# A change to a kernel

A Trainium2 kernel in raw Bass. Each change is traced through the code before it is run; then its result is given, and at the end why.

## The inputs

From the reference program:

~~~python
D_MODEL = 1024
BATCH = 1
SEQ = 256
DEPTH = 2
DEC_BATCH = 1
DEC_SEQ = 64
PAST_LEN = 512
CHUNK = 64
N_HEADS = 8
HEAD_DIM = 64
D_ATTN = N_HEADS * HEAD_DIM
IDX_HEADS = 8
IDX_DIM = 64
TOPK_MAX = 256
D_CONF = 512
CONF_WIDTH = 31
D_SC = 512
SC_WIDTH = 3
N_BRANCH = 3
D_BRANCH = 512
D_FF = 2816
N_EXPERTS = 8
TOP_K_EXPERTS = 2
D_FF_EXPERT = 1408
N_DENSE = (DEPTH + 1) // 2
N_MOE = DEPTH // 2
EPS = 1e-6
SPLIT_SIZES = (D_ATTN, HEAD_DIM, HEAD_DIM, IDX_HEADS * IDX_DIM, IDX_DIM, IDX_HEADS,
               2 * D_CONF, 3 * D_SC, N_BRANCH * D_MODEL)
D_IN = D_ATTN + 2 * HEAD_DIM + IDX_HEADS * IDX_DIM + IDX_DIM + IDX_HEADS + 2 * D_CONF + 3 * D_SC + N_BRANCH * D_MODEL
kernel_name = "streaming_hybrid_dsa_conformer_shortconv"
~~~

The reference program's inputs, by name, type and shape:

~~~text
x_prompt: float32 [1, 256, 1024]
x_sample: float32 [1, 64, 1024]
cache_k: float32 [2, 1, 512, 64]
cache_v: float32 [2, 1, 512, 64]
cache_idx_k: float32 [2, 1, 512, 64]
state_conv_conformer: float32 [2, 1, 30, 512]
state_conv_short: float32 [2, 1, 2, 512]
c_prompt: float32 [1, 1024]
c_sample: float32 [1, 1024]
w_ada: float32 [2, 1024, 6144]
b_ada: float32 [2, 6144]
g_norm_mix: float32 [2, 1024]
g_norm_ffn: float32 [2, 1024]
w_in: float32 [2, 1024, 6856]
w_dw_conf: float32 [2, 31, 512]
b_dw_conf: float32 [2, 512]
ln_conf_g: float32 [2, 512]
ln_conf_b: float32 [2, 512]
w_dw_short: float32 [2, 3, 512]
w_branch: float32 [2, 3, 512, 1024]
w_out: float32 [2, 1024, 1024]
w_ffn_in: float32 [1, 1024, 5632]
w_ffn_out: float32 [1, 2816, 1024]
w_router: float32 [1, 1024, 8]
b_router: float32 [1, 8]
w_exp_in: float32 [1, 8, 1024, 2816]
w_exp_out: float32 [1, 8, 1408, 1024]
g_final: float32 [1024]
~~~

## The kernel

This version passes the check below. Parts that the changes do not touch are left out, as marked.

~~~python
from contextlib import ExitStack
import numpy as np
import concourse.bass as bass
from concourse import mybir
F32 = mybir.dt.float32
F32R = mybir.dt.float32r
U32 = mybir.dt.uint32
I32 = mybir.dt.int32
ALU = mybir.AluOpType
ACT = mybir.ActivationFunctionType
AX = mybir.AxisListType.X
P = 128
D = 1024
DC = D // P
TP, TS = 256, 64
T = TP + TS
TW = T + TS
DEPTH = 2
# ... lines 19 to 21 left out
NH, HD = 8, 64
# ... lines 23 to 26 left out
BC = DB // P
CW, SW = 31, 3
DFF, DFE, NE = 2816, 1408, 8
FC, EC = DFF // P, DFE // P
# ... lines 31 to 48 left out
R_BADA, R_GMIX, R_GFFN, R_BDW, R_LNG, R_LNB, R_WSH, R_GFIN = 0, 48, 56, 64, 68, 72, 76, 88
NROWS = 96
SLOTS = 4
# ... lines 52 to 68 left out
NOUT = len(OUT_ROWS) - 1
NFFN = FC + 2 * NOUT
SPLIT = ([("glu", 0), ("glu", 1), ("qkv", 2), ("qkv", 4), ("qkv", 3), ("glu", 2), ("glu", 3), ("qkv", 5), ("qkv", 6)]
# ... lines 72 to 84 left out
ADA_AT_FFN = {1: (0, 10), 4: (0, 11), 7: (1, 0), 10: (1, 1), 13: (1, 2), 16: (1, 3), 19: (1, 4), 21: (1, 5)}
def plan():
    ring, pair, tmp, side = {}, {}, {}, {}
# ... lines 88 to 99 left out
    for l in range(DEPTH):
        for j in range(2):
            chunk("qkv", l, j)
            if j in ADA_AT_QKV[l]:
                ada(l, ADA_AT_QKV[l][j])
        for s, (stage, j) in enumerate(SPLIT[:NPROJ]):
            chunk(stage, l, j)
            if s in ADA_AT_SPLIT[l]:
                for h in range(2):
                    side[l, 2 * ADA_AT_SPLIT[l][s] + h] = len(side)
        for stage in ("short", "attn", "conf", "out"):
            for j in range(4):
# ... lines 112 to 118 stand in the diff
            for k in range(NFFN):
                if k < FC:
                    chunk("ffn", l, k)
                else:
                    ring["ffn", l, k] = n
                    n += 1
                if k in ADA_AT_FFN:
                    ada(*ADA_AT_FFN[k])
        else:
            for k in range(CPP):
                chunk("moe", l, k)
    return ring, pair, tmp, side
def build(nc, x_prompt, x_sample, cache_k, cache_v, cache_idx_k, state_conv_conformer, state_conv_short,
# ... lines 132 to 135 left out
    ring_no, pair_no, tmp_before, side_no = plan()
    with ExitStack() as ctx:
        def sb(name, shape, dt=F32):
            return ctx.enter_context(nc.sbuf_tensor(name, shape, dt))
        def sem(name):
            return ctx.enter_context(nc.semaphore(name))
        xT = sb("xT", [P, DC, T])
        tok = sb("tok", [P, 3 * D])
        loads = ctx.enter_context(ExitStack())
        ring = loads.enter_context(nc.sbuf_tensor("ring", [P, SLOTS, SLOT], F32))
        loads.close()
        ring_lo = sb("ring_lo", [P, SLOTS, SLOT], F32R)
# ... lines 148 to 151 left out
        tmp = early.enter_context(nc.sbuf_tensor("tmp", [P, 2, 2, T], F32))
# ... lines 153 to 157 left out
        rstd = sb("rstd", [P, T])
# ... lines 159 to 162 left out
        mods = sb("mods", [P, DEPTH, 48, 2])
        gain = sb("gain", [P, DEPTH, 2, DC, 2])
# ... lines 165 to 181 left out
        def mb(name, shape, dt=F32):
            return mixer.enter_context(nc.sbuf_tensor(name, shape, dt))
        loads = ctx.enter_context(ExitStack())
        hT = loads.enter_context(nc.sbuf_tensor("hT", [P, DC, T], F32))
# ... lines 186 to 209 left out
        h_hi = dense.enter_context(nc.sbuf_tensor("h_hi", [P, DC, T], F32R))
        h_lo = dense.enter_context(nc.sbuf_tensor("h_lo", [P, DC, T], F32R))
# ... lines 212 to 216 left out
        def eb(name, shape, dt=F32):
            return experts.enter_context(nc.sbuf_tensor(name, shape, dt))
# ... lines 219 to 267 left out
        def we_raw(k):
            u = k % MSLOTS
            return ring[:, u, :] if u < SLOTS else more[:, u - SLOTS, :]
        def we_lo(k):
            u = k % MSLOTS
            return ring_lo[:, u, :] if u < SLOTS else more_lo[:, u - SLOTS, :]
# ... lines 274 to 287 left out
        def ada_rows(l, k):
            buf = side[:, side_no[l, k] % SIDES, :] if (l, k) in side_no else ring[:, ring_no["ada", l, k] % SLOTS, :]
# ... lines 290 to 294 left out
        mmp = ctx.enter_context(nc.psum_tensor("mmp", [P, 4, 512], F32))
        lg = ctx.enter_context(nc.psum_tensor("lg", [P, 1024], F32))
        px = ctx.enter_context(nc.psum_tensor("px", [P, 512], F32))
        py = ctx.enter_context(nc.psum_tensor("py", [P, 512], F32))
        consts_ready = sem("consts_ready")
        w_full = [sem(f"w_full{i}") for i in range(SLOTS)]
        side_full = [sem(f"side_full{i}") for i in range(SIDES)]
        ada_done = sem("ada_done")
        e_full = [sem(f"e_full{i}") for i in range(MSLOTS)]
        chunk_done = sem("chunk_done")
        slot_free = [sem(f"slot_free{i}") for i in range(SLOTS)]
# ... lines 306 to 311 stand in the diff
        hT_lo_ready = sem("hT_lo_ready")
        half_done = sem("half_done")
        merged_hi_ready = sem("merged_hi_ready")
        merged_lo_ready = sem("merged_lo_ready")
        xg_split = sem("xg_split")
        hidT_split = sem("hidT_split")
        pair_evac = sem("pair_evac")
        tmp_ready = sem("tmp_ready")
        tmp_free = sem("tmp_free")
        c_loaded = sem("c_loaded")
# ... lines 322 to 331 left out
        x_ready = sem("x_ready")
# ... lines 333 to 335 left out
        xn_step = sem("xn_step")
        xn_ready = sem("xn_ready")
        h_ready = sem("h_ready")
# ... lines 339 to 413 left out
        def slot_view(slot, k, n):
            return ring[:, slot, 0:k * n].rearrange("p (k n) -> p k n", k=k)
# ... lines 416 to 447 left out
        def _(sp):
            def load(n, parts, it=None, fills=1):
                if it is not None:
                    sp.wait_ge(slot_free[n % SLOTS], it * fills + n // SLOTS)
                elif n >= SLOTS:
                    sp.wait_ge(slot_free[n % SLOTS], n // SLOTS)
                assert len(parts) == 2
                for dst, src in parts:
                    sp.dma_start(dst, src).then_inc(w_full[n % SLOTS], 16)
            def halves(v, src, k):
                return [(v[:, 0:k // 2], src[:, 0:k // 2]), (v[:, k // 2:k], src[:, k // 2:k])]
            def cols(n, src, c0, k=DC, width=2 * P):
# ... lines 460 to 491 left out
            for l in range(DEPTH):
# ... lines 493 to 543 left out
                else:
# ... lines 545 to 562 left out
                    for k in range(CPP):
                        if k < SLOTS:
                            sp.wait_ge(slot_free[k], (n0 - 1 - k) // SLOTS + 1)
                        elif k < MSLOTS:
                            sp.wait_ge(x_ready, DC // 2 * (2 * l + 2))
                        else:
                            sp.wait_ge(chunk_done, n0 + k - MSLOTS + 1)
# ... lines 570 to 575 left out
                    def pass_loads(p, is_last):
# ... lines 577 to 579 left out
                        for k in range(CPP):
                            sp.wait_ge(chunk_done, p * CPP + (n0 + k - MSLOTS + 1))
# ... lines 582 to 589 left out
        def _(pool):
# ... lines 591 to 603 left out
            for l in range(DEPTH):
                pool.wait_ge(cache_copied, 7)
                if l > 0:
                    pool.wait_ge(x_ready, DC // 2 * (2 * l + 1))
# ... lines 608 to 612 left out
                for stage, buf, op, os in (("glu", u_conf, UC_P, UC_S), ("cxs", u_short, US_P, US_S)):
                    for j in range(BC):
                        t = tmp_before[stage, l] + j
                        pool.wait_ge(tmp_ready, t + 1)
# ... lines 617 to 620 left out
                        nc.gpsimd.sem_inc(tmp_free, 1)
# ... lines 622 to 632 left out
            nc.gpsimd.sem_inc(y_free, 1)
            with pool.Fori(0, last) as p:
                pool.wait_ge(y_saved, p * 16 + 16)
                nc.gpsimd.sem_inc(y_free, 1)
            pool.wait_ge(xg_stored, 16 * 6)
            for c, (dst, landed) in enumerate(((x_tok, early_rows), (y_late, late_rows))):
                if c == 1:
                    pool.wait_ge(y_saved, last * 16 + 16)
                    nc.gpsimd.sem_inc(y_free, 1)
# ... lines 642 to 645 left out
        def _(pe):
# ... lines 647 to 650 left out
            def w_wait(n, it=None):
                if it is None:
                    pe.wait_ge(w_full[n % SLOTS], 32 * (n // SLOTS + 1))
                else:
                    pe.wait_ge(w_full[n % SLOTS], it * 32 + 32 * (n // SLOTS + 1))
            def pair_wait(q):
                if q >= 2:
                    pe.wait_ge(pair_evac, q - 1)
            def pair_chunk(stage, l, j, rhs, k=DC, blocks=((0, P), (P, P)), each=None, width=2 * P):
                n, q = ring_no[stage, l, j], pair_no[stage, l, j]
                w_wait(n)
                pair_wait(q)
                v = slot_view(n % SLOTS, k, width)
                for b, (c0, m) in enumerate(blocks):
                    for i in range(k):
                        if each is not None and b == 0:
                            each(i)
                        ins = nc.tensor.matmul(mmp[0:m, 2 * (q % 2) + b, 0:T], v[:, i, c0:c0 + m], rhs(i),
                                               start=(i == 0), stop=(i == k - 1))
                ins.then_inc(chunk_done, 1)
            def three(out, w_hi, w_lo, x_hi, x_lo, is_first, is_last):
                nc.tensor.matmul(out, w_hi, x_hi, start=is_first, stop=False)
                nc.tensor.matmul(out, w_hi, x_lo, start=False, stop=False)
                return nc.tensor.matmul(out, w_lo, x_hi, start=False, stop=is_last)
            def split_chunk(l, s, between, x_lo):
# ... lines 676 to 678 left out
                pair_wait(q)
                for r in range(2):
# ... lines 681 to 683 left out
                    hi, lo = [x.rearrange("p (k n) -> p k n", k=4)
# ... lines 685 to 695 left out
                    ins.then_inc((half_done, chunk_done)[r], 1)
            def ada_pair(l, m):
                g = ADA_PAIRS * l + m
                if g >= ADA_PAIRS + ADA_AHEAD:
                    pe.wait_ge(mods_added, g)
                elif g >= ADA_LATE:
                    pe.wait_ge(mods_added, g - 1)
                elif g >= ADA_FIRST:
                    pe.wait_ge(mods_added, g)
                elif g >= 3:
                    pe.wait_ge(mods_added, g - 2)
                sums = ada_sums(l, m)
                for h in range(2):
                    beside = (l, 2 * m + h) in side_no
                    if beside:
                        n = side_no[l, 2 * m + h]
                        pe.wait_ge(side_full[n % SIDES], 32 * (n // SIDES + 1))
                    else:
                        w_wait(ring_no["ada", l, 2 * m + h])
                    v = ada_rows(l, 2 * m + h)
                    for i in range(4):
                        for b in range(4):
                            ins = nc.tensor.matmul(sums[32 * b:32 * b + 32, :], c32[:, 4 * h + i, :],
                                                   v[:, i, P * b:P * (b + 1)], start=(h == 0 and i == 0),
                                                   stop=(h == 1 and i == 3))
                    ins.then_inc(ada_done if beside else chunk_done, 1)
# ... lines 722 to 732 left out
            def h_rhs(i):
                return hT[:, i, :]
            def h_each(k):
                return lambda i: pe.wait_ge(h_ready, DC * k + i + 1)
            batch = [0]
            def pro(trs):
# ... lines 739 to 742 left out
                for out, in_, k in trs(mmp[:, b % 4, :]):
# ... lines 744 to 777 left out
                                                      hraw[0:SH, l, 1, j * P:(j + 1) * P], ident[0:SH, 0:SH])
                    ins.then_inc(cache_tr, 1)
            pe.wait_ge(c_ready, 1)
            ada_pair(0, 0)
            norm_sums(0)
            for m in range(1, ADA_FIRST):
                ada_pair(0, m)
                ada_turn(0, m - 1)
            ada_turn(0, ADA_FIRST - 1)
            for l in range(DEPTH):
# ... lines 788 to 795 stand in the diff
                    if l == 0:
                        pe.wait_ge(cache_copied, 7)
                    pe.wait_ge(pair_evac, pair_no["qkv", l, 4] + 1)
                    for t in range(3):
                        bank = (lg[:, 0:512], lg[:, 512:1024], px)[t]
                        for dst, src, k in ((0, kT, P), (P, ikT, P), (2 * P, viwT, HD + NH)):
                            ins = nc.tensor.transpose(bank[:, dst:dst + k], src[0:k, t * P:(t + 1) * P],
                                                      ident[0:k, 0:k])
                        ins.then_inc(kv_tr, 1)
                def score_head(h):
                    s = slice(HD * (h % 2), HD * (h % 2) + HD)
# ... lines 807 to 811 left out
                    nc.tensor.matmul(py[:, P:P + TP], q[:, P:TP], ikT[s, 0:TP], start=True, stop=True)
                    qs = q[:, TP:TP + 2 * TS]
# ... lines 814 to 816 left out
                def state_transposes():
# ... lines 818 to 820 left out
                    for s, (buf, c0, w) in enumerate(((u_conf, UC_P + TP - CH, CH), (u_conf, UC_S + TS - CH, CH),
                                                      (u_short, US_P + TP - SH, SH), (u_short, US_S + TS - SH, SH))):
# ... lines 823 to 826 left out
                def logits(u):
                    g = NUNITS * l + u
                    pe.wait_ge(lm_done, g) if g else None
                    if u < 8:
                        t, p, keys = u // 4, u % 4, P * (u // 4 + 1)
                        for h in range(2):
                            s = slice(HD * h, HD * h + HD)
                            ins = nc.tensor.matmul(lg[:, h * 512:h * 512 + keys], qT[s, p, t * P:(t + 1) * P],
                                                   kT[s, 0:keys], start=True, stop=True)
                    else:
                        for h in range(2):
                            s = slice(HD * h, HD * h + HD)
                            for a, b in ((0, PAST), (PAST, NKS)):
                                ins = nc.tensor.matmul(lg[s, a:b], qT[s, u - 8, TP:T], kTs[s, l, a:b],
# ... lines 841 to 882 left out
                for s in range(NPROJ):
# ... lines 884 to 903 left out
                    if s in ADA_AT_SPLIT[l]:
                        ada_pair(l, ADA_AT_SPLIT[l][s])
                    if s == S_STATE:
                        state_transposes()
                for j in range(4):
# ... lines 909 to 912 left out
                    pair_chunk("short", l, j, lambda i: shortT[:, i, :], BC)
                for j in range(4):
                    if j == 0:
                        pe.wait_ge(conv_ready, l + 1)
                        group(px[:, 0:TP], [(ones[:], conv[:, c, 0:TP]) for c in range(BC)])
                        group(px[:, TP:T], [(ones[:], conv[:, c, UC_S - CH:UC_S - CH + TS])
                                            for c in range(BC)]).then_inc(ln_sum, 1)
                        pe.wait_ge(attn_copied, NUNITS * (l + 1))
                    if j == 1:
                        pe.wait_ge(ln_sq, l + 1)
                        group(py[:, 0:T], [(ones[:], hT[:, BC + c, :]) for c in range(BC)]).then_inc(ln_ss, 1)
                    pair_chunk("attn", l, j, lambda i: attnT[:, i, :], BC)
                for j in range(4):
                    pair_chunk("conf", l, j, lambda i: confT[:, i, :], BC,
                               each=(lambda i: pe.wait_ge(conf_ready, BC * l + i + 1)) if j == 0 else None)
                for j in range(4):
                    split_chunk(l, NPROJ + j, lambda: None, merged_lo)
                    if j >= 1:
                        norm_sums(2 * l + 1, (2 * j - 2, 2 * j - 1))
                norm_sums(2 * l + 1, (DC - 2, DC - 1))
                if l % 2 == 0:
                    def split_weights(k, rows, width):
# ... lines 935 to 941 stand in the diff
                            for b in range(2):
# ... lines 943 to 950 stand in the diff
                            h, r = (k - FC) // NOUT, (k - FC) % NOUT
                            r0, r1 = OUT_ROWS[r], OUT_ROWS[r + 1]
                            if k == FC:
                                pe.wait_ge(pair_evac, pair_no["ffn", l, FC - 1] + 1)
                            if k == FC + NOUT:
                                pe.wait_ge(mods_added, ADA_PAIRS + ADA_AHEAD)
                            hi, lo = split_weights(k, r1 - r0, 4 * P)
                            if h == 0:
                                pe.wait_ge(hid_ready, r1)
                            for f in range(r0, r1):
                                for b in range(4):
                                    c = slice(b * P, (b + 1) * P)
                                    ins = three(out_bank(h, b), hi[:, f - r0, c], lo[:, f - r0, c], hid_hi[:, f, :],
                                                hid_lo[:, f, :], f == 0, f == FC - 1)
                        ins.then_inc(chunk_done, 1)
                        if k - 1 in ADA_AT_FFN:
                            ada_turn(*ADA_AT_FFN[k - 1])
                        if k in ADA_AT_FFN:
                            ada_pair(*ADA_AT_FFN[k])
                else:
                    for c in range(DC):
                        pe.wait_ge(h_ready, DC * (2 * l + 1) + c + 1)
                    pe.wait_ge(router_loaded, 32)
                    for t in range(3):
                        m = P if t < 2 else TS
                        ts = slice(t * P, t * P + m)
                        ins = group(px[0:m, t * NE:(t + 1) * NE],
                                    [(hT[:, c, ts], wr[:, c, :]) for c in range(DC)] + [(ones[0:1, 0:m], br[0:1, :])])
                    ins.then_inc(rt_done, 1)
                    for b in range(6):
# ... lines 981 to 984 left out
                        for j in range(4):
                            ins = nc.tensor.transpose(mmp[0:m, b % 4, j * P:(j + 1) * P],
                                                      hT[:, 4 * g + j, t * P:t * P + m], ident[:])
# ... lines 988 to 1006 left out
                    base = NFFN
# ... lines 1008 to 1015 left out
                    def run_pass(p, is_last):
# ... lines 1017 to 1020 left out
                        def three(bank, x_hi, x_lo, w_hi, w_lo, is_first, is_last):
                            nc.tensor.matmul(bank, x_hi, w_hi, start=is_first, stop=False)
                            nc.tensor.matmul(bank, x_hi, w_lo, start=False, stop=False)
                            return nc.tensor.matmul(bank, x_lo, w_hi, start=False, stop=is_last)
                        pe.wait_ge(xg_split, p + 1)
                        k = 0
                        for g, w in enumerate(GW):
                            for role in range(2):
# ... lines 1029 to 1034 left out
                                for r in range(0, DC, 4):
                                    hi, lo = weights(k, 4, w)
# ... lines 1037 to 1039 left out
                                    ins.then_inc(chunk_done, 1)
# ... lines 1041 to 1045 left out
                        for f0, f1 in zip(OUT_AT, OUT_AT[1:]):
                            hi, lo = weights(k, f1 - f0, D)
# ... lines 1048 to 1054 left out
                            ins.then_inc(chunk_done, 1)
# ... lines 1056 to 1075 left out
            pe.wait_ge(h_ready, DC * 5)
# ... lines 1077 to 1086 left out
        def _(act):
            copy = nc.scalar.copy
# ... lines 1089 to 1107 left out
            def ada_evac(l, m):
                g = ADA_PAIRS * l + m
                for h in range(2):
                    if (l, 2 * m + h) in side_no:
                        act.wait_ge(ada_done, side_no[l, 2 * m + h] + 1)
                    else:
                        chunk_wait(ring_no["ada", l, 2 * m + h])
                if g >= 2:
                    act.wait_ge(mod_tr, g - 1)
                copy(modrow[:, g % 2, :], ada_sums(l, m)).then_inc(mod_copied, 1)
            def mods_bias(l, m):
                act.wait_ge(mod_tr, ADA_PAIRS * l + m + 1)
                for b in range(4):
                    j = 4 * m + b
                    ins = nc.scalar.activation(mods[:, l, j, :], ada_turned(l, m)[:, 32 * b:32 * b + 2], ACT.Identity,
                                               bias=vec[:, l, R_BADA + j:R_BADA + j + 1])
                ins.then_inc(mods_added, 1)
            def square(k, j):
                act.wait_ge(x_ready, DC // 2 * k + j + 1)
                c = slice(2 * j, 2 * j + 2)
                nc.scalar.activation(sq(k)[:, c, :], xT[:, c, :], ACT.Square).then_inc(sq_ready, 1)
            def norm_std(k):
                act.wait_ge(sum_ready, k + 1)
                nc.scalar.activation(std[:], py[:, 0:T], ACT.Sqrt, scale=1.0 / D,
                                     bias=eps[:, 0:1]).then_inc(std_ready, 1)
            def norm_scale(k, gain_of, shift_of):
                for c in range(DC):
                    act.wait_ge(xn_ready, DC * k + c + 1)
                    b = shift_of(c)
                    nc.scalar.activation(hT[:, c, 0:TP], hT[:, c, 0:TP], ACT.Identity, scale=gain_of(c),
                                         bias=0.0 if b is None else b).then_inc(h_ready, 1)
            def norm(k, gain_of, shift_of, pairs=range(DC // 2)):
                for j in pairs:
                    square(k, j)
                norm_std(k)
                norm_scale(k, gain_of, shift_of)
            def chunk_wait(n, split=False):
                act.wait_ge(chunk_done, n + 1)
                if not split:
                    act.sem_inc(slot_free[n % SLOTS], 1)
# ... lines 1148 to 1151 left out
            def to_tmp(stage, l, j, f0, f1, t, split=False):
                chunk_wait(ring_no[stage, l, j], split)
                if t >= 2:
                    act.wait_ge(tmp_free, t - 1)
                nc.scalar.activation(tmp[:, t % 2, 0, :], pair(stage, l, j, 0), f0)
                nc.scalar.activation(tmp[:, t % 2, 1, :], pair(stage, l, j, 1), f1).then_inc(tmp_ready, 1)
                act.wait_ge(tmp_ready, t + 1)
                act.sem_inc(pair_evac, 1)
            for l in range(DEPTH):
                def gain_of(which):
                    return lambda c: gain[:, l, which, c, 0:1]
                def shift_of(which):
                    return lambda c: mods[:, l, 24 * which + c, 0:1]
# ... lines 1165 to 1178 left out
                for c in range(DC):
                    act.wait_ge(h_ready, DC * 2 * l + c + 1)
                    copy(hT_hi[:, c, :], hT[:, c, :]).then_inc(hT_hi_ready, 1)
                for j, (dst, dst_s) in enumerate(((kT, kTs), (ikT, ikTs))):
                    chunk_wait(ring_no["qkv", l, j])
                    copy(dst[:, 0:T], pair("qkv", l, j, 0))
                    copy(dst[:, T:TW], pair("qkv", l, j, 0)[:, TP:T])
                    copy(dst_s[:, l, PAST:NKS], pair("qkv", l, j, 0)[:, TP:T]).then_inc(pair_evac, 1)
                def mix_high(s, r):
                    n = ring_no[(SPLIT[s][0], l, SPLIT[s][1])]
                    act.wait_ge(w_full[n % SLOTS], 32 * (n // SLOTS + 1))
                    if s >= 2 and r == 0:
                        act.wait_ge(half_done, NSPLIT * l + s - 1)
                    if s >= 2 and r == 1:
                        act.wait_ge(chunk_done, ring_no[(SPLIT[s - 2][0], l, SPLIT[s - 2][1])] + 1)
                    copy(mix_hi(l, s, r), mix_rows(ring, l, s, r)).then_inc(mix_hi_ready, 1)
# ... lines 1195 to 1199 left out
                def kv_copies():
                    if l:
                        act.wait_ge(stored, 16 * 10 * l)
                    for t in range(3):
                        act.wait_ge(kv_tr, 3 * l + t + 1)
                        bank = (lg[:, 0:512], lg[:, 512:1024], px)[t]
                        copy(kvtok[:, t, :], bank[:, 0:328]).then_inc(kv_copied, 1)
# ... lines 1207 to 1211 left out
                def relu_head(h):
# ... lines 1213 to 1217 left out
                    nc.scalar.activation(rel[:, h % 2, P + TP:960], lg[:, 0:NKS], ACT.Relu,
                                         scale=HD ** -0.5).then_inc(rel_ready, 1)
                def evac(stage, j):
# ... lines 1221 to 1224 left out
                    chunk_wait(ring_no[stage, l, j])
# ... lines 1226 to 1240 left out
                    ins.then_inc(pair_evac, 1)
                def state_copies():
                    for s, (w, dst) in enumerate(((CH, pconf), (CH, sconf), (SH, pshort), (SH, sshort))):
                        act.wait_ge(st_tr, 4 * l + s + 1)
                        bank = (lg[:, 0:512], lg[:, 512:1024], px, py)[s]
                        copy(st_out[0:w, s, :], bank[0:w, :]).then_inc(st_copied, 1)
                        act.wait_ge(st_copied, 4 * l + s + 1)
                        act.dma_start(dst[l, 0], st_out[0:w, s, :]).then_inc(stored, 16)
                def attn_copy(u):
# ... lines 1250 to 1254 left out
                    copy(dst, src).then_inc(attn_copied, 1)
# ... lines 1256 to 1312 left out
                for j in range(4):
                    if j < len(TICKS_SHORT):
                        unit_tick(TICKS_SHORT[j])
                    to_tmp("short", l, j, ACT.Copy, ACT.Copy, tmp_before["short", l] + j)
                for j in range(4):
                    if j == 0:
                        act.wait_ge(xc_ready, l + 1)
                        nc.scalar.activation(hT[:, BC:2 * BC, :], hT[:, 0:BC, :], ACT.Square).then_inc(ln_sq, 1)
                    to_tmp("attn", l, j, ACT.Copy, ACT.Copy, tmp_before["attn", l] + j)
                    if j == 0:
                        act.wait_ge(ln_ss, l + 1)
                        nc.scalar.activation(std[:], py[:, 0:T], ACT.Sqrt, scale=1.0 / DB,
                                             bias=eps[:, 0:1]).then_inc(ln_std, 1)
                act.wait_ge(ln_n, l + 1)
                for c in range(BC):
                    ins = nc.scalar.activation(confT[:, c, :], hT[:, c, :], ACT.Silu,
                                               scale=vec[:, l, R_LNG + c:R_LNG + c + 1],
                                               bias=vec[:, l, R_LNB + c:R_LNB + c + 1]).then_inc(conf_ready, 1)
                def high(k):
                    size = ffn_size(k)
                    n = ring_no["ffn", l, k]
                    act.wait_ge(w_full[n % SLOTS], 32 * (n // SLOTS + 1))
                    if k >= 2:
                        act.wait_ge(chunk_done, ring_no["ffn", l, k - 2] + 1)
                    copy(wd_hi[:, k % 2, 0:size], ring_flat(n, size)).then_inc(hi_ready, 1)
                def merged_high(j):
                    act.wait_ge(merged_ready, 4 * l + j + 1)
                    c = slice(2 * j, 2 * j + 2)
                    copy(hT_hi[:, c, :], merged[:, c, :]).then_inc(merged_hi_ready, 1)
                for stage in ("conf", "out"):
                    for j in range(4):
                        if stage == "out" and j < 2:
                            mix_high(NPROJ + 2 + j, 0)
                        if stage == "out" and j >= 1:
                            square(2 * l + 1, j - 1)
# ... lines 1348 to 1354 stand in the diff
                            merged_high(j - 1)
                        if stage == "conf" and 1 <= j < 3:
                            for r in range(2):
                                mix_high(NPROJ + j - 1, r)
# ... lines 1359 to 1365 stand in the diff
                        if k + 2 < NFFN:
                            high(k + 2)
                        if k in ADA_AT_FFN:
                            ada_evac(*ADA_AT_FFN[k])
                else:
                    norm(2 * l + 1, gain_of(1), shift_of(1), pairs=(3,))
                    act.wait_ge(stored, 16 * 10 * DEPTH)
                    for b in range(6):
                        t, g = b // 2, b % 2
                        m = P if t < 2 else TS
                        act.wait_ge(ht_tr, b + 1)
                        copy(x_tok[0:m, t, g * 512:(g + 1) * 512], mmp[0:m, b % 4, :]).then_inc(ht_copied, 1)
                    n0, base = ring_no["moe", l, 0], NFFN
                    def high(k, p=None):
# ... lines 1380 to 1383 left out
                        else:
                            act.wait_ge(e_full[k % MSLOTS], p * (32 * CPP // MSLOTS) + full)
                            act.wait_ge(chunk_done, p * CPP + (n0 + k - AHEAD + 1))
                        copy(we_hi(k)[:, 0:sizes[kk]], we_raw(k)[:, 0:sizes[kk]]).then_inc(hi_ready, 1)
                    def gathered():
                        copy(xg_hi[:], lg[:, :].rearrange("p (c s) -> p c s", c=DC)).then_inc(xg_ready, 1)
                    def hid_copy(b):
                        w = min(4, EC - 4 * b)
                        copy(hidT_hi[:, 4 * b:4 * b + w, :],
# ... lines 1393 to 1404 left out
                    act.sem_inc(y_evac, 1)
                    def run_pass(p, is_last):
                        for k in range(CPP):
                            act.wait_ge(chunk_done, p * CPP + (n0 + k + 1))
                            if k in (1, 5, 9):
                                g = k // 4
                                w = GW[g]
                                nc.scalar.activation(hid_tok[:, 512 * g:512 * g + w], mmp[:, 2 * (g % 2), 0:w],
# ... lines 1413 to 1437 left out
                    for t in range(3):
                        m = P if t < 2 else TS
                        nc.scalar.activation(x_tok[0:m, t, :], x_tok[0:m, t, :], ACT.Copy,
                                             scale=w_ab[0:m, 0, t:t + 1]).then_inc(early_scaled, 1)
# ... lines 1442 to 1451 left out
        def _(dve):
            V = nc.vector
            steps = [0]
            def link(ins):
                steps[0] += 1
                ins.then_inc(dve_step, 1)
                dve.wait_ge(dve_step, steps[0])
# ... lines 1459 to 1474 left out
            dve.sem_inc(x_ready, DC // 2)
# ... lines 1476 to 1491 left out
            def mods_add(l, m):
# ... lines 1493 to 1497 left out
                dve.sem_inc(mods_added, 1)
# ... lines 1499 to 1503 left out
            def norm_stats(k):
                dve.wait_ge(std_ready, k + 1)
                link(V.reciprocal(rstd[:], std[:]))
            def norm_apply(k):
                for c in range(DC + 1):
                    if c < DC:
                        V.tensor_tensor(hT[:, c, :], xT[:, c, :], rstd[:], ALU.mult).then_inc(xn_step, 1)
                    if c > 0:
                        dve.wait_ge(xn_step, DC * k + c)
                        j, cols = c - 1, hT[:, c - 1, TP:T]
# ... lines 1514 to 1518 left out
                        ins.then_inc(xn_ready, 1)
            def norm(k):
                norm_stats(k)
                norm_apply(k)
# ... lines 1523 to 1525 left out
            for l in range(DEPTH):
# ... lines 1527 to 1532 left out
                def mix_low(s, r):
                    dve.wait_ge(mix_hi_ready, 2 * (NSPLIT * l + s) + r + 1)
                    V.tensor_tensor(mix_rows(ring_lo, l, s, r), mix_rows(ring, l, s, r),
                                    mix_hi(l, s, r).bitcast(F32), ALU.subtract).then_inc(mix_lo_ready, 1)
                def hT_lows(cs):
                    dve.wait_ge(chunk_done, ring_no["qkv", l, 1] + 1)
                    for c in cs:
                        dve.wait_ge(hT_hi_ready, DC * l + c + 1)
                        V.tensor_tensor(hT_lo[:, c, :], hT[:, c, :], hT_hi[:, c, :].bitcast(F32),
                                        ALU.subtract).then_inc(hT_lo_ready, 1)
# ... lines 1543 to 1590 left out
                def short_gate():
                    dve.wait_ge(pair_evac, pair_no["bgate", l, 1] + 1)
# ... lines 1593 to 1595 left out
                    dve.sem_inc(short_ready, 1)
# ... lines 1597 to 1613 left out
                def unit(u, count):
# ... lines 1615 to 1630 left out
                    if u < 8:
                        link(V.reciprocal(prec[:], psums[:]))
                        v3 = prob[:, 0:2 * keys].rearrange("p (h k) -> p h k", h=2)
                        V.tensor_tensor(v3, v3, prec[:].unsqueeze(2).broadcast_to([P, 2, keys]),
                                        ALU.mult).then_inc(prob_ready, 1)
                    else:
                        link(V.reciprocal(prec[:, 0:1], psums[:, 0:1]))
                        V.tensor_scalar(prob[:], prob[:], prec[:, 0:1], None, ALU.mult).then_inc(prob_ready, 1)
# ... lines 1639 to 1672 left out
                def merge(stage, j, gate0, is_first):
                    t = tmp_before[stage, l] + j
                    dve.wait_ge(tmp_ready, t + 1)
# ... lines 1676 to 1678 left out
                    if is_first:
                        V.tensor_tensor(dst, both, g_ap, ALU.mult).then_inc(tmp_free, 1)
                        dve.wait_ge(tmp_free, t + 1)
                    else:
                        link(V.tensor_tensor(both, both, g_ap, ALU.mult))
                        V.tensor_tensor(dst, dst, both, ALU.add).then_inc(tmp_free, 1)
                        dve.wait_ge(tmp_free, t + 1)
                dve.wait_ge(tmp_free, tmp_before["short", l])
                for j in range(4):
                    conv_taps(len(taps) if j == 3 else TAPS_SHORT)
                    if j == 3:
                        dve.sem_inc(conv_ready, 1)
                    merge("short", j, 2 * DC, True)
                for j in range(4):
                    if j == 0:
                        dve.wait_ge(ln_sum, l + 1)
                        link(V.tensor_scalar(mean[:], px[:, 0:T], 1.0 / DB, None, ALU.mult))
                        for src, ts in segs(conv, 0, UC_S - CH):
                            ins = V.tensor_tensor(hT[:, 0:BC, ts], src, bcast(mean[:, ts], BC, ts.stop - ts.start),
                                                  ALU.subtract)
                            link(ins)
                        dve.sem_inc(xc_ready, 1)
                    merge("attn", j, 0, False)
                    if j == 0:
                        dve.wait_ge(ln_std, l + 1)
                        link(V.reciprocal(rstd[:], std[:]))
                        V.tensor_tensor(hT[:, 0:BC, :], hT[:, 0:BC, :], bcast(rstd[:], BC, T),
                                        ALU.mult).then_inc(ln_n, 1)
                def merged_low(j):
                    dve.wait_ge(merged_hi_ready, 4 * l + j + 1)
                    c = slice(2 * j, 2 * j + 2)
                    V.tensor_tensor(merged_lo[:, c, :], merged[:, c, :], hT_hi[:, c, :].bitcast(F32),
                                    ALU.subtract).then_inc(merged_lo_ready, 1)
                for j in range(4):
                    merge("conf", j, DC, False)
                    dve.sem_inc(merged_ready, 1)
# ... lines 1715 to 1720 left out
                def add_to_x(j, src, which):
                    for s, ts in enumerate((slice(0, TP), slice(TP, T))):
                        ins = V.scalar_tensor_tensor(xT[:, j, ts], src[:, ts], mods[:, l, 24 * which + 16 + j, s:s + 1],
                                                     xT[:, j, ts], ALU.mult, ALU.add)
                    return ins
                def low(k):
                    n = ring_no["ffn", l, k]
                    size = ffn_size(k)
                    dve.wait_ge(hi_ready, k + 1)
                    V.tensor_tensor(wd_lo[:, k % 2, 0:size], ring[:, n % SLOTS, 0:size],
                                    wd_hi[:, k % 2, 0:size].bitcast(F32), ALU.subtract).then_inc(lo_ready, 1)
                    dve.wait_ge(lo_ready, k + 1)
                    dve.sem_inc(slot_free[n % SLOTS], 1)
                dve.wait_ge(mods_added, (ADA_LATE, DEPTH * ADA_PAIRS)[l])
                gains(l, 1)
                for j in range(4):
                    if j < 2:
                        for r in range(2):
                            mix_low(NPROJ + 2 + j, r)
                    if j == 3 and l % 2 == 0:
# ... lines 1741 to 1758 stand in the diff
                            dve.wait_ge(tmp_ready, t + 1)
                            V.tensor_tensor(hidf[:, k % 2, :], tmp[:, t % 2, 0, :], tmp[:, t % 2, 1, :],
                                            ALU.mult).then_inc(tmp_free, 1)
                            dve.wait_ge(tmp_free, t + 1)
                            V.tensor_copy(hid_hi[:, k, :], hidf[:, k % 2, :]).then_inc(hid_step, 1)
                            dve.wait_ge(hid_step, k + 1)
                            V.tensor_tensor(hid_lo[:, k, :], hidf[:, k % 2, :], hid_hi[:, k, :].bitcast(F32),
                                            ALU.subtract).then_inc(hid_ready, 1)
                        elif (k - FC) % NOUT == NOUT - 1:
                            h = (k - FC) // NOUT
                            dve.wait_ge(chunk_done, ring_no["ffn", l, k] + 1)
                            for b in range(4):
                                ins = add_to_x(4 * h + b, out_bank(h, b), 1)
                                if b % 2:
                                    link(ins)
                                    dve.sem_inc(x_ready, 1)
                        if k + 2 < NFFN:
                            low(k + 2)
                        if k - 2 in ADA_AT_FFN:
                            mods_add(*ADA_AT_FFN[k - 2])
                    gains(1, 0)
                else:
                    norm(2 * l + 1)
# ... lines 1782 to 1788 left out
                    link(V.tensor_scalar(pass_no, no, -(NE - 1.0), None, ALU.add))
                    link(V.tensor_scalar(pass_k, no, NE - 1.5, None, ALU.is_lt))
                    link(V.tensor_tensor(pass_k, pass_k, no, ALU.mult))
# ... lines 1792 to 1804 left out
                    V.tensor_tensor(member, chosen[:, 0], chosen[:, 1], ALU.add).then_inc(member_ready, 1)
                    V.tensor_tensor(gap, top_t[:, :, 1], top_t[:, :, 0], ALU.subtract).then_inc(gap_ready, 1)
# ... lines 1807 to 1809 left out
                    link(V.scalar_tensor_tensor(row_0, rank[:, :, 0:1], 1.0, member[:, :, 0:1], ALU.add, ALU.mult))
                    link(V.tensor_scalar(row_0, row_0, -1.0, None, ALU.add))
# ... lines 1812 to 1838 left out
                    dve.sem_inc(passes_ready, 1)
                    n0, base = ring_no["moe", l, 0], NFFN
                    def low(k, p=None):
# ... lines 1842 to 1844 left out
                        V.tensor_tensor(we_lo(k)[:, 0:size], we_raw(k)[:, 0:size], we_hi(k)[:, 0:size].bitcast(F32),
                                        ALU.subtract).then_inc(lo_ready, 1)
                    def low_gathered(count):
                        dve.wait_ge(xg_ready, count)
                        V.tensor_tensor(xg_lo[:], lg[:, :].rearrange("p (c s) -> p c s", c=DC), xg_hi[:].bitcast(F32),
                                        ALU.subtract).then_inc(xg_split, 1)
                    def low_hid(b, count):
                        w = min(4, EC - 4 * b)
                        dve.wait_ge(hidT_ready, count)
                        V.tensor_tensor(hidT_lo[:, 4 * b:4 * b + w, :],
                                        (px, py, px)[b][:, 0:w * P].rearrange("p (f s) -> p f s", f=w),
                                        hidT_hi[:, 4 * b:4 * b + w, :].bitcast(F32),
                                        ALU.subtract).then_inc(hidT_split, 1)
# ... lines 1858 to 1871 left out
                    dve.sem_inc(ab_ready, 1)
                    last = dve.value_load(pass_i[0:1, NP:NP + 1], min_val=NE - 1, max_val=NP - 1)
                    def run_pass(p, is_last):
                        for k in range(CPP):
                            if k in (3, 7, 11):
                                g = k // 4
                                dve.wait_ge(chunk_done, p * CPP + (n0 + k + 1))
                                dve.wait_ge(silu_ready, p * 3 + (g + 1))
                                h = hid_tok[:, 512 * g:512 * g + GW[g]]
                                V.tensor_tensor(h, h, mmp[:, 2 * (g % 2) + 1, 0:GW[g]], ALU.mult).then_inc(hg_ready, 1)
# ... lines 1882 to 1894 left out
                    for t in range(3):
                        m = P if t < 2 else TS
                        dve.wait_ge(early_scaled, t + 1)
                        V.scalar_tensor_tensor(y_late[0:m, t, :], y_late[0:m, t, :], w_ab[0:m, 1, t:t + 1],
                                               x_tok[0:m, t, :], ALU.mult, ALU.add).then_inc(rows_summed, 1)
                    for c in range(DC):
                        dve.wait_ge(sum_tr, c + 1)
                        ins = add_to_x(c, sum_bank(c)[:, 0:T], 1)
                        if c % 2:
                            link(ins)
                            dve.sem_inc(x_ready, 1)
            norm(4)
            for b in range(6):
# ... lines 1908 to 1910 left out
                V.tensor_copy(x_tok[0:m, t, g * 512:(g + 1) * 512], mmp[0:m, b % 4, :]).then_inc(y_copied, 1)
# ... lines 1912 to 1934 left out
~~~

## The check

Each version is built for the chip and then run in the instruction-level simulator with its race detector on. The run must end, and the outputs must be finite and agree with the reference within bounds. A version can fail by a data race, a semaphore race, a deadlock, NaN or inf, wrong values, a read of memory that it has not written, or a refusal by the build. The simulator fills memory that was never written with NaN and refuses most reads of bytes that still belong to an earlier tile.

## Change 1, to the kernel above

~~~diff
--- before.py
+++ after.py
@@ -112,7 +112,7 @@
                 chunk(stage, l, j)
         for stage in ("glu", "cxs", "short", "attn", "conf", "out"):
             tmp[stage, l] = t
-            t += 4
+            t += 4 if stage != "out" else 3
         if l % 2 == 0:
             tmp["ffn_in", l] = t
             t += FC
@@ -306,6 +306,7 @@
         hi_ready = sem("hi_ready")
         lo_ready = sem("lo_ready")
         hl_ready = sem("hl_ready")
+        hh_ready = sem("hh_ready")
         mix_hi_ready = sem("mix_hi_ready")
         mix_lo_ready = sem("mix_lo_ready")
         hT_hi_ready = sem("hT_hi_ready")
@@ -788,8 +789,17 @@
                 if l:
                     pe.wait_ge(x_ready, DC // 2 * 2 * l + 3)
                     norm_sums(2 * l)
-                pair_chunk("qkv", l, 0, h_rhs, blocks=((0, P),), width=P, each=h_each(2 * l))
-                pair_chunk("qkv", l, 1, h_rhs, blocks=((0, P),), width=P)
+                for j in range(2):
+                    w_wait(ring_no["qkv", l, j])
+                    pair_wait(pair_no["qkv", l, j])
+                for i in range(DC):
+                    pe.wait_ge(h_ready, DC * 2 * l + i + 1)
+                    for j in range(2):
+                        ins = nc.tensor.matmul(mmp[:, 2 * (pair_no["qkv", l, j] % 2), 0:T],
+                                               slot_view(ring_no["qkv", l, j] % SLOTS, DC, P)[:, i, :], hT[:, i, :],
+                                               start=(i == 0), stop=(i == DC - 1))
+                        if i == DC - 1:
+                            ins.then_inc(chunk_done, 1)
                 ada_pair(l, ADA_AT_QKV[l][1])
                 def kv_transposes():
                     pe.wait_ge(mods_added, ADA_PAIRS * l + ADA_AT_QKV[l][1] + 1)
@@ -935,7 +945,21 @@
                         pe.wait_ge(lo_ready, k + 1)
                         return [w[:, k % 2, 0:rows * width].rearrange("p (k n) -> p k n", k=rows)
                                 for w in (wd_hi, wd_lo)]
-                    for k in range(NFFN):
+                    firsts = [split_weights(k, DC, 2 * P) for k in range(2)]
+                    for k in range(2):
+                        pair_wait(pair_no["ffn", l, k])
+                    for i in range(DC):
+                        pe.wait_ge(hl_ready, i + 1)
+                        for k in range(2):
+                            hi, lo = firsts[k]
+                            for b in range(2):
+                                c = slice(b * P, (b + 1) * P)
+                                ins = three(mmp[:, 2 * (pair_no["ffn", l, k] % 2) + b, 0:T], hi[:, i, c], lo[:, i, c],
+                                            h_hi[:, i, :], h_lo[:, i, :], i == 0, i == DC - 1)
+                            if i == DC - 1:
+                                ins.then_inc(chunk_done, 1)
+                    ada_pair(*ADA_AT_FFN[1])
+                    for k in range(2, NFFN):
                         if k < FC:
                             hi, lo = split_weights(k, DC, 2 * P)
                             pair_wait(pair_no["ffn", l, k])
@@ -943,8 +967,6 @@
                                 out = mmp[:, 2 * (pair_no["ffn", l, k] % 2) + b, 0:T]
                                 c = slice(b * P, (b + 1) * P)
                                 for i in range(DC):
-                                    if k == 0 and b == 0:
-                                        pe.wait_ge(hl_ready, i + 1)
                                     ins = three(out, hi[:, i, c], lo[:, i, c], h_hi[:, i, :], h_lo[:, i, :], i == 0,
                                                 i == DC - 1)
                         else:
@@ -1348,7 +1370,8 @@
                         if stage == "out" and j == 3 and l % 2 == 0:
                             high(0)
                             high(1)
-                        to_tmp(stage, l, j, ACT.Copy, ACT.Copy, tmp_before[stage, l] + j)
+                        if stage == "conf" or j < 3:
+                            to_tmp(stage, l, j, ACT.Copy, ACT.Copy, tmp_before[stage, l] + j)
                         if stage == "out" and j < 2:
                             mix_high(NPROJ + 2 + j, 1)
                         if stage == "conf" and j >= 1:
@@ -1359,7 +1382,14 @@
                         if stage == "conf" and j == 3:
                             merged_high(3)
                 if l % 2 == 0:
-                    norm(2 * l + 1, gain_of(1), shift_of(1), pairs=(3,))
+                    square(2 * l + 1, 3)
+                    norm_std(2 * l + 1)
+                    for c in range(DC):
+                        act.wait_ge(xn_ready, DC * (2 * l + 1) + c + 1)
+                        nc.scalar.activation(hT[:, c, 0:TP], hT[:, c, 0:TP], ACT.Identity, scale=gain_of(1)(c),
+                                             bias=shift_of(1)(c)).then_inc(h_ready, 1)
+                        act.wait_ge(h_ready, DC * (2 * l + 1) + c + 1)
+                        copy(h_hi[:, c, :], hT[:, c, :]).then_inc(hh_ready, 1)
                     for k in range(NFFN):
                         if k < FC:
                             to_tmp("ffn", l, k, ACT.Silu, ACT.Copy, tmp_before["ffn_in", l] + k, split=True)
@@ -1741,18 +1771,35 @@
                         low(0)
                         low(1)
                     t = tmp_before["out", l] + j
-                    dve.wait_ge(tmp_ready, t + 1)
-                    add_to_x(2 * j, tmp[:, t % 2, 0, :], 0)
-                    add_to_x(2 * j + 1, tmp[:, t % 2, 1, :], 0).then_inc(tmp_free, 1)
-                    dve.wait_ge(tmp_free, t + 1)
-                    dve.sem_inc(x_ready, 1)
+                    if j < 3:
+                        dve.wait_ge(tmp_ready, t + 1)
+                        add_to_x(2 * j, tmp[:, t % 2, 0, :], 0)
+                        add_to_x(2 * j + 1, tmp[:, t % 2, 1, :], 0).then_inc(tmp_free, 1)
+                        dve.wait_ge(tmp_free, t + 1)
+                        dve.sem_inc(x_ready, 1)
+                q = pair_no["out", l, 3]
+                dve.wait_ge(pair_evac, q)
+                dve.wait_ge(chunk_done, ring_no["out", l, 3] + 1)
+                for b in range(2):
+                    ins = add_to_x(6 + b, mmp[:, 2 * (q % 2) + b, 0:T], 0)
+                link(ins)
+                dve.sem_inc(x_ready, 1)
+                dve.sem_inc(pair_evac, 1)
                 if l % 2 == 0:
-                    norm(2 * l + 1)
-                    for c in range(DC):
-                        dve.wait_ge(h_ready, DC * (2 * l + 1) + c + 1)
-                        link(V.tensor_copy(h_hi[:, c, :], hT[:, c, :]))
-                        V.tensor_tensor(h_lo[:, c, :], hT[:, c, :], h_hi[:, c, :].bitcast(F32),
-                                        ALU.subtract).then_inc(hl_ready, 1)
+                    norm_stats(2 * l + 1)
+                    n1 = DC * (2 * l + 1)
+                    for c in range(DC + 2):
+                        if c < DC:
+                            V.tensor_tensor(hT[:, c, :], xT[:, c, :], rstd[:], ALU.mult).then_inc(xn_step, 1)
+                        if 0 < c <= DC:
+                            dve.wait_ge(xn_step, n1 + c)
+                            cols = hT[:, c - 1, TP:T]
+                            V.tensor_scalar(cols, cols, gain[:, l, 1, c - 1, 1:2], mods[:, l, 23 + c, 1:2],
+                                            ALU.mult, ALU.add).then_inc(xn_ready, 1)
+                        if c > 1:
+                            dve.wait_ge(hh_ready, c - 1)
+                            V.tensor_tensor(h_lo[:, c - 2, :], hT[:, c - 2, :], h_hi[:, c - 2, :].bitcast(F32),
+                                            ALU.subtract).then_inc(hl_ready, 1)
                     for k in range(NFFN):
                         if k < FC:
                             t = tmp_before["ffn_in", l] + k
~~~

### Trace

1. Hunks in order.
 - plan(): `out` takes 3 `tmp` turns instead of 4, so later `tmp_before` numbers shift.
 - New semaphore `hh_ready`.
 - PE qkv 0 and 1: two width-P chunks interleaved over i, in `mmp` banks 0 and 2; `chunk_done` twice.
 - PE ffn 0 and 1: interleaved over i in four banks behind `hl_ready`; `ada_pair(*ADA_AT_FFN[1])` follows, and the loop begins at 2.
 - The inner `hl_ready` wait is removed.
 - ACT: `to_tmp` is skipped for stage `out`, j = 3.
 - ACT: the second norm of the dense layer is written out, with `h_hi` copied by ACT and counted by `hh_ready`.
 - DVE: out 3 is added to `xT` straight from PSUM, with `x_ready` and `pair_evac` incremented; the norm is pipelined and writes `h_lo`.

2. The tmp numbers. Could some user still count 4? Suppose `out` starts at t0. ACT fills t0, t0+1 and t0+2, raising `tmp_ready` to t0+3; DVE raises `tmp_free` to t0+3. `ffn_in` starts at t0+3, so ffn 0 waits `tmp_free` >= t0+2 and DVE waits `tmp_ready` >= t0+4, which ffn 0's own fill supplies. Both sides take `t % 2` from the same table. The counts agree.

3. qkv interleaving. Pairs q and q+1 have opposite parity, so the outputs start in bank 0 and bank 2. The Trainium skill's page on PSUM says `first_mm` clears bits only in the bank it writes, so alternating groups in two banks keep their sums. The operands are width P in both the old and new form. Both `w_wait` and `pair_wait` precede the loop; q+1 needs `pair_evac` >= q, all of it from earlier pairs. At i = 7 chunk 0 increments `chunk_done`, then chunk 1, in ring order. `h_ready` is waited before each i. This closes.

4. ffn 0 and 1. `firsts` waits `lo_ready` for 1 and 2; DVE issues `low(0)` and `low(1)` at j = 3, before its out 3 block, and ACT issues `high(0)` and `high(1)` before the skipped `to_tmp`. Neither needs an ffn matmul. The four output banks are distinct. `pair_wait` for ffn 1 needs `pair_evac` to include out 3, and DVE supplies that before the norm. `ADA_AT_FFN` has key 1 and not 0, and the old loop ran that pair after ffn 1. The turn for it comes with `k - 1 in ADA_AT_FFN` at k = 2, still inside the loop. This closes.

5. DVE reading PSUM for out 3. `scalar_tensor_tensor` has one tensor input from `mmp` and one from `xT`; the gate is a pointer scalar in SBUF, so the one-PSUM-tensor limit holds. The data is ordered by `dve.wait_ge(chunk_done, ring_no["out", l, 3] + 1)`. `dve.wait_ge(pair_evac, q)` places every earlier increment first, then DVE makes it q+1. ffn 0's evacuation on ACT depends on `hl_ready`, which DVE raises later, so the increments of `pair_evac` have one order. `link(ins)` stands before both increments. This closes.

6. The norm. At c = 0 DVE writes `hT[:, 0]`; at c = 1 it waits `xn_step` >= n1+1 and scales the sample columns; at c = 2 it waits `hh_ready` >= 1. ACT writes prompt columns after `xn_ready`, waits its own `h_ready`, copies all of `h_hi[:, 0]` and increments `hh_ready`. The last trip c = 9 waits `hh_ready` >= 8. The modulation index 23 + c equals 24 + (c - 1). Every `h_hi` byte is written under that name before DVE or PE reads it, and no cycle appears: ACT chunk c needs only `xn_ready` c+1, given before the wait for `hh_ready` c+1.

7. What else went with the skipped `to_tmp`? Its first line is `chunk_wait(ring_no[stage, l, j], split)`, and that helper holds `act.wait_ge(chunk_done, n + 1)` and `if not split: act.sem_inc(slot_free[n % SLOTS], 1)`. The old call for `out` passed no `split`, so it took the default False and freed the ring slot. The removed call thus carried four effects: the chunk wait, the tmp fill, the `pair_evac` increment and the `slot_free` increment. The new DVE block restores the wait and `pair_evac`. Does it restore `slot_free`? Its increments are `dve_step` by `link`, `x_ready` and `pair_evac`. None touches `slot_free`. The only added ACT lines increment `sq_ready`, `std_ready`, `h_ready` and `hh_ready`; PE's added lines increment `chunk_done`.

8. Who waits for it? Let n = `ring_no["out", 0, 3]`. SP's `load` runs `sp.wait_ge(slot_free[n % SLOTS], n // SLOTS)`. For chunk n+4, in the same slot, the threshold is n//4 + 1, one for each of the occupants n%4, ..., n. Without out 3's increment the count reaches only n//4. As an example, n = 43: slot 3 has held 3, 7, ..., 43, eleven occupants; chunk 47 waits for 11 and 10 arrive. The next increment of that slot can only come after chunk 47 is consumed.

9. Could another printed line give the increment? `low(k)` on DVE frees slots for ffn chunks only, under `ring_no["ffn", l, k]`; `mix_low` frees none. Lines 1715 to 1720 and 676 to 695 are left out, but they are unchanged, and the old program already had ACT's increment beside them; an extra one would have let SP overwrite a slot early. The count therefore was exact before and is short by one now.

10. Following it forward. n+1, n+2 and n+3 load, as their slots were freed by out 0, 1 and 2. ffn 0 is n+1 and ffn 1 is n+2; the following entries belong to the ada pair (0, 10) and later ffn chunks. SP queues loads in order and stops at chunk n+4. PE then stops at the `w_wait` or, through `high` and `low`, the `lo_ready` wait for that chunk. ACT and DVE wait on it in turn. Layer 0 cannot finish on any schedule.

11. Weighing. The arithmetic, PSUM banks and norm ordering close in the printed lines. The lost `slot_free` increment is met on every schedule in layer 0's FFN, before any output is complete. The forecast is a hang, with SP waiting for ever on `slot_free`.

Verdict before the run: it deadlocks (chance of passing: 4 in 100).

### Result

The version deadlocked.

~~~text
DeadlockException: Deadlock detected!
simulate(): machine quiescent with 47 timeline(s) still parked — deadlock:
  core 0 I-12019: parked on SemWait { wait: SyncWait { sync_type: semaphore, id: 124, ant_name: Some("hi_ready"), wait_mode: sem_ge_imm, wait_value: Some(3), wait_reg: None }, receive_overhead_ns: 7 }
  core 0 I-1291: parked on SemWait { wait: SyncWait { sync_type: semaphore, id: 152, ant_name: Some("x_ready"), wait_mode: sem_ge_imm, wait_value: Some(12), wait_reg: None }, receive_overhead_ns: 35 }
  core 0 I-267: parked on SemWait { wait: SyncWait { sync_type: semaphore, id: 122, ant_name: Some("slot_free2"), wait_mode: sem_ge_imm, wait_value: Some(14), wait_reg: None }, receive_overhead_ns: 0 }
  core 0 I-4010: parked on SemWait { wait: SyncWait { sync_type: semaphore, id: 103, ant_name: Some("w_full2"), wait_mode: sem_ge_imm, wait_value: Some(480), wait_reg: None }, receive_overhead_ns: 29 }
[cut]
~~~

## Trying a fix

Steps 7 and 8 found it. I-267 waits for `slot_free2` at 14, and I-4010 for `w_full2` at 480 = 32 * 15: both fit chunk 58, behind out 3 at 54. The message is cut. ACT must free that slot after `chunk_done`; an `else` with `chunk_wait` restores both for each layer.

~~~diff
--- before.py
+++ after.py
@@ -1373,4 +1373,6 @@
                         if stage == "conf" or j < 3:
                             to_tmp(stage, l, j, ACT.Copy, ACT.Copy, tmp_before[stage, l] + j)
+                        else:
+                            chunk_wait(ring_no[stage, l, j])
                         if stage == "out" and j < 2:
                             mix_high(NPROJ + 2 + j, 1)
~~~

The `else` branch gives `slot_free` one increment for out 3 in both layers, after PE has finished reading the slot. SP's wait for the next occupant counts it, and later increments follow that load, so no semaphore race is added. PE's out 3 needs nothing that ACT issues after the wait, so the wait closes no cycle. The main risk is an ordering fault hidden by the deadlock, for instance in left-out lines that share memory with `h_hi`; the printed norm and pair counts close. Chance of passing: 88 in 100.

The patched version passed the check.

The patch adds a wait and an increment. A wait cannot end a deadlock, so the increment is what cured it. With both in place the simulator found no ordering fault; the patched version was not run on a chip. The patch cures the fault and keeps the change; ACT only waits once more for out 3. "ACT must free that slot" is too strong: DVE, after its own `dve.wait_ge(chunk_done, ring_no["out", l, 3] + 1)`, could. That out 3 is entry 54 rests on left-out lines of `plan()`.

## Why change 1 failed

The code decides the rule: every ring occupant whose successor `load` fetches must free its slot once, because SP's threshold there is `n // SLOTS`. Before the change the default `split=False` of `to_tmp` kept it for out 3. A chip would hang too, since the Trainium skill's page on debugging hangs lists unsatisfiable semaphore waits as a cause (not run).

The trace in hindsight. Step 7 decided it by listing the four effects of the removed `to_tmp` and finding `slot_free` unrestored; step 8 gave the arithmetic. Its n = 43 was an example; the message fits n = 54, and entry 58 is n + 4 as step 10 said. Step 10's ring places for the ada pair rest on unprinted code, so which engine holds the `w_full2` wait stays open. The deadlock and the pass of the patched version settle step 9's doubt: no unseen line supplied the increment.

To carry over. When a change moves a buffer's consumer to another engine and drops a helper call, expand the helper, its default arguments included, and match each semaphore increment, above all the one that frees the loader's ring slot.
